# A change to a kernel

A Trainium2 kernel in Tile for eight cores. Each change is traced through the code before it is run; then its result is given, and at the end why.

## The inputs

From the reference program:

~~~python
D_MODEL = 1024
BATCH = 1
SEQ = 2048
DEPTH = 1
HEAD_DIM = 64
N_MIXERS = 4
GROUP_WIDTH = D_MODEL // N_MIXERS
GROUP_HEADS = GROUP_WIDTH // HEAD_DIM
CHUNK = 128
POOL_WINDOWS = (2, 4, 8, 16)
POOL_GROUPS = len(POOL_WINDOWS)
POOL_GROUP_DIM = GROUP_WIDTH // POOL_GROUPS
WINDOW = 128
SWA_Q_HEADS = GROUP_HEADS
SWA_KV_HEADS = 2
SWA_GROUP = SWA_Q_HEADS // SWA_KV_HEADS
SB_HEADS = GROUP_HEADS
SB_BLOCK = 128
N_BUCKETS = 32
MAX_DISTANCE = 128
D_FF = ((8 * D_MODEL // 3 + 255) // 256) * 256
EPS = 1e-6
IN_SIZES = (GROUP_WIDTH, GROUP_WIDTH, GROUP_WIDTH,
            GROUP_WIDTH, SWA_KV_HEADS * HEAD_DIM, SWA_KV_HEADS * HEAD_DIM,
            GROUP_WIDTH, GROUP_WIDTH, GROUP_WIDTH)
D_IN = sum(IN_SIZES)
kernel_name = "hybrid_parallel_headgroup_trunk"
_first_inputs = setup_float32
_narrow_inputs = setup_float32
~~~

## The kernel

This version passes the check below. Parts that the changes do not touch are left out, as marked.

~~~python
import math
import ml_dtypes
import numpy as np
from concourse import bass, mybir
from concourse.replica_groups import get_cc_xor_peer_info
BF = mybir.dt.bfloat16
F32 = mybir.dt.float32
F16 = mybir.dt.float16
AF = mybir.ActivationFunctionType
OP = mybir.AluOpType
AX = mybir.AxisListType
EPS = 1e-6
NEG = -1e30
WINS = (2, 4, 8, 16)
GROUPS = [list(range(8))]
def input_shard_spec():
    return {}
def _bucket(d):
    if d < 16:
        return d
    large = 16 + int(np.float32(np.log(np.float32(d) / np.float32(16.0))) / np.float32(math.log(8.0)) * np.float32(16))
    return min(large, 31)
def _tables():
    k = np.arange(128)
    ident = np.eye(128)
    anti = np.eye(128)[::-1]
    negu = -(k[:, None] >= k[None, :]).astype(np.float64)
    nego = -np.ones((128, 128))
    tril = (k[:, None] <= k[None, :]).astype(np.float64)
    c1 = np.concatenate([ident, anti, tril], axis=1)
    ch = np.concatenate([negu, nego], axis=1)
    wins = np.array([[WINS[2 * pr + p // 64] for p in range(128)] for pr in range(2)]).T[:, :, None]
    tok = np.arange(256)[None, None, :]
    c2 = []
    for c in range(8):
        i = np.arange(16)
        valid = k[:, None] < c + 8 * i[None, :]
        m = np.where(valid, 0.0, NEG)
        mm = np.tile(m, (1, 4))
        hz = np.full((128, 8), 0.0 if c == 0 else 1.0)
        inv = 1.0 / (np.minimum(tok + 1, wins) if c == 0 else wins + 0 * tok)
        neg = np.full((128, 8), NEG if c == 0 else 0.0)
        c2.append(np.concatenate([mm, hz, inv.reshape(128, 512), neg], axis=1))
    c2 = np.concatenate(c2, axis=0)
    oh = np.zeros((33, 384))
    for i in range(384):
        d = 255 - i
        if 0 <= d < 128:
            oh[_bucket(d), i] = 1.0
        else:
            oh[32, i] = NEG
    bf = ml_dtypes.bfloat16
    return c1.astype(bf), c2.astype(bf), oh.astype(bf), ch.astype(np.float16)
def kernel(tc, ins, outs):
    nc = tc.nc
    ds = bass.ds
    x = ins["x"][0]
    w_in = ins["w_in"][0].rearrange("(k p) n -> p k n", p=128)
# ... lines 59 to 62 left out
    c1d = nc.inline_tensor(c1n, name="tab1")
    c2d = nc.inline_tensor(c2n, name="tab2")
    ohd = nc.inline_tensor(ohn, name="tab3")
    chd = nc.inline_tensor(chn, name="tab4")
    pid = nc.partition_id()
    sb = tc.alloc_tile_pool(name="sb", bufs=1)
    ps = tc.alloc_tile_pool(name="ps", bufs=1, space=bass.MemoryType.PSUM)
    dr = tc.alloc_tile_pool(name="dr", bufs=1, space=bass.MemoryType.DRAM)
    V, A, GP, T, SY = nc.vector, nc.scalar, nc.gpsimd, nc.tensor, nc.sync
    cur = [0]
    def at(shape, dt, name, off=None, bufs=1):
        n = int(np.prod(shape[1:])) * (4 if dt == F32 else 2)
        n = (n + 63) // 64 * 64
        if off is None:
            off = cur[0]
            cur[0] += n * bufs
        def make():
            return sb.tile(list(shape), dt, name=name, tag=name, offset=off, bufs=bufs)
        return make() if bufs == 1 else make
    wo = at([128, 8, 1024], BF, "wo")
    xs = at([128, 2, 1024], BF, "xs")
    wk = at([128, 8, 256], BF, "wk", off=cur[0])
    wv = at([128, 8, 256], BF, "wv", off=cur[0] + 4096)
    x1 = at([128, 2, 1024], F32, "x1")
    ysend = at([128, 8, 6, 32], BF, "ysend")
    yrecv = at([128, 8, 6, 32], BF, "yrecv")
    yl = at([128, 6, 8, 32], BF, "yl")
    IDT = at([128, 128], BF, "IDT")
    C1 = at([128, 2 * 128], BF, "C1")
    CH = at([128, 256], F16, "CH")
    C2 = at([128, 520], BF, "C2")
    MK = at([128, 72], BF, "MK")
    gn = at([128, 32], F32, "gn")
    nfin = at([128, 1024], BF, "nfin")
    gffb = at([128, 1024], BF, "gffb")
    nhalf = at([128, 8], F32, "nhalf")
    junk = at([128, 1024], BF, "junk")
    jv = at([128, 256], BF, "jv")
    jk2 = at([128, 1024], BF, "jk2")
    small_off = cur[0]
    cur[0] += 64 * 56
    small_n = [0]
    def small(shape, name):
        o = small_off + 64 * small_n[0]
        small_n[0] += 1
        assert small_n[0] <= 56
        return sb.tile(list(shape), F32, name=name, tag=name, offset=o, bufs=1)
    ident = IDT[:]
    anti = C1[:, 0:128]
    tril = C1[:, 128:256]
    negU = CH[:, 0:128]
    negO = CH[:, 128:256]
    l0 = cur[0]
    xc = at([128, 3, 1024], BF, "xc")
    xhat = at([128, 1024], BF, "xhat", bufs=2)
    kmine = at([128, 512], BF, "kmine")
    vmine = at([128, 512], BF, "vmine")
    qmine = at([128, 8, 2, 32], BF, "qmine")
    qrecv = at([128, 8, 2, 32], BF, "qrecv")
# ... lines 122 to 125 left out
    Y = at([128, 2, 3, 256], F32, "Y")
    l1, cur[0] = cur[0], l0
    hT = at([128, 8, 256], BF, "hT")
    xh2 = at([128, 1024], BF, "xh2", bufs=2)
# ... lines 130 to 135 left out
    s0 = cur[0]
    kall = at([128, 8, 512], BF, "kall")
    vall = at([128, 8, 512], BF, "vall")
    steps = {0: list(range(7, -1, -1)), 1: list(range(15, -1, -1))}
    def lo_of(t, j):
        return max(16 * j - 128 * t, 0)
    spA = {(t, j): at([128, 4, 128 - lo_of(t, j)], F16, f"sp{t}_{j}") for t in (0, 1) for j in steps[t]}
    wz = [at([128, 4, 128], BF, f"wz{i}") for i in range(8)]
    qz = at([128, 4, 256], BF, "qz")
    Rb = at([128, 4, 128], F16, "Rb", bufs=5)
    s1 = cur[0]
    e0 = cur[0]
    wq = at([128, 8, 256], BF, "wq")
    wa = at([128, 8, 512], BF, "wa")
# ... lines 150 to 167 left out
    pw = at([128, 2, 128], BF, "pw")
    psc = at([128, 256], BF, "psc")
    Yn = at([128, 2, 3, 256], BF, "Yn")
    M2 = at([128, 4, 256], BF, "M2")
    M2b = at([128, 4, 256], BF, "M2b")
    G = at([128, 128], BF, "G")
    G2 = at([128, 128], BF, "G2")
    rb = at([128, 4], BF, "rb")
    oht = at([128, 384], BF, "oht")
    gsb = at([128, 384], BF, "gsb")
    snk = at([128, 4], BF, "snk")
    e1 = cur[0]
    LIM = 212800
    print("offs", s0, s1, e0, e1)
    assert e1 <= LIM, e1
    npre = (LIM - e0) // 8192
    post = [LIM // 64 * 64 - 8192 * (i + 1) for i in range((LIM - e1) // 8192)]
    places = post + [e0 + 8192 * i for i in range(npre - len(post))]
    places = places[:11]
    npre = len(places)
    later = [s0 + 22 * 2048 + 8192 * i for i in range((s1 - s0 - 22 * 2048) // 8192)]
    places += later[: 11 - len(places)]
    n10 = len(places)
    places += places[: 11 - len(places)]
    print("places", npre, n10, len(post))
    wg = [at([128, 8, 512], BF, f"wg{i}", off=places[i]) for i in range(11)]
    wd = at([128, 22, 1024], BF, "wd", off=s0)
    def mm(name, bank):
        return ps.tile([128, 512], F32, name=name, tag=f"{name}_{bank}", offset=2048 * bank, bufs=1)
    def tp(name, bank):
        return ps.tile([128, 8, 128], BF, name=name, tag=f"{name}_{bank}", offset=2048 * bank, bufs=1)
    xcv = x.rearrange("(b p) d -> b p d", p=128)
    xsv = x.rearrange("(i r) d -> r i d", r=8)
    def ld(dst, src):
        SY.dma_start(out=dst, in_=src)
    guard = tc.manual_schedule()
    guard.__enter__()
    warm = junk[:, 0:512]
    V.memset(warm, 0.0)
    V.memset(nhalf[:], -0.5)
    A.dma_start(out=IDT[:], in_=c1d[:, 0:128])
    for t in range(2):
        ld(xc[:, 1 + t, :], xcv[ds(2 * pid + t, 1)].rearrange("b p d -> p (b d)"))
    A.dma_start(out=G[0:8, :], in_=ins["norm_mix"][0].rearrange("(k p) -> k p", p=128))
    ld(wk[:], w_in[:, :, 1536:1792])
    ld(wq[:], w_in[:, :, 1280:1536])
    ld(xc[:, 0, :], xcv[ds((2 * pid + 15) % 16, 1)].rearrange("b p d -> p (b d)"))
    ld(MK[:], c2d[ds(pid * 128, 128), 0:72])
    ld(wa[:], w_in[:, :, 0:512])
    ld(wv[:], w_in[:, :, 1792:2048])
    A.activation(out=jk2[:, 0:8], in_=nhalf[:], func=AF.Gelu_apprx_tanh)
    GP.memset(rb[:], 1.0)
    GP.dma_start(out=rb[0:32, :], in_=ins["rel_bias"][:, :])
    GP.dma_start(out=oht[0:33, :], in_=ohd[:, :])
    GP.memset(pw[:], 0.0)
    for i in range(1, 8):
        GP.memset(wz[i][:, :, 0:16 * i], 0.0)
    GP.memset(vc[:, :, :, 64:65], 1.0)
    V.memset(qz[:], 0.0)
    V.memset(qcz[:], 0.0)
    ccx = tc.collective(replica_groups=GROUPS, shared_outs=[kall[:], qrecv[:], vall[:]], sems=3)
    cc = ccx.__enter__()
    pwarm = mm("pwarm", 5)
    for i in range(11):
        T.matmul(pwarm[:], lhsT=warm[:, 0:128], rhs=warm, start=True, stop=True)
    def rstd_of(ss, n, name):
        shp = list(ss.shape)
        r = small(shp, name)
        V.tensor_scalar(out=r[:], in0=ss, scalar1=1.0 / n, scalar2=EPS, op0=OP.mult, op1=OP.add)
        GP.tensor_tensor(out=r[:], in0=r[:], in1=nhalf[:, 0:shp[1]], op=OP.pow)
        return r
    gmix, gout, sgub = gn[:, 0:8], gn[:, 16:24], gn[:, 24:28]
    ssq = small([128, 3], "ssq")
    nrm = {}
    def norm_a(idx, src):
        sa = small([128, 2], f"sa{idx}")
        A.activation(out=jk2[:, 0:512], in_=src[:, 0:512], func=AF.Square, scale=1.0 / 32,
                     accum_out=sa[:, 0:1])
        V.scalar_tensor_tensor(out=junk[:, 512:1024], in0=src[:, 512:1024], scalar=1.0 / 1024, in1=src[:, 512:1024],
                               op0=OP.mult, op1=OP.mult, accum_out=sa[:, 1:2])
        r = small([128, 1], f"rin{idx}")
        V.tensor_scalar(out=r[:], in0=sa[:, 0:1], scalar1=sa[:, 1:2], scalar2=EPS, op0=OP.add, op1=OP.add)
        GP.tensor_tensor(out=r[:], in0=r[:], in1=nhalf[:, 0:1], op=OP.pow)
        nrm[idx] = r
    def norm_x(idx, src):
        xh = xhat()
        V.tensor_scalar(out=xh[:], in0=src, scalar1=nrm[idx][:, 0:1], scalar2=None, op0=OP.mult)
        nrm[idx] = xh
    def norm_t(idx, b0, b1):
        pa, pb = tp("xtp", b0), tp("xtp", b1)
        for k in range(8):
            T.transpose((pa if k < 5 else pb)[:, k, :], nrm[idx][:, k * 128:(k + 1) * 128], ident)
        nrm[idx] = pa, pb
    def norm_e(idx, dst, col):
        pa, pb = nrm[idx]
        for a, b in ((0, 3), (3, 5)):
            V.tensor_tensor(out=dst[:, a:b, col:col + 128], in0=pa[:, a:b, :],
                            in1=gmix[:, a:b].unsqueeze(2).broadcast_to([128, b - a, 128]), op=OP.mult)
        for k in range(5, 8):
            A.activation(out=dst[:, k, col:col + 128], in_=pb[:, k, :], func=AF.Copy, scale=gmix[:, k:k + 1])
# ... lines 268 to 271 left out
    V.tensor_copy(out=gn[:, 0:8], in_=gps[:, 0, 0:8])
# ... lines 273 to 277 left out
    norm_e(1, xTc, 256)
    pg = mm("pg", 5)
    T.matmul(pg[0:4, 0:384], lhsT=rb[0:33, :], rhs=oht[0:33, :], start=True, stop=True)
    norm_a(2, xc[:, 0, :])
    pks = [mm("pk", 3), mm("pk", 2)]
    for t in range(2):
        for m in range(2):
            for k in range(8):
                T.matmul(pks[m][:, t * 128:t * 128 + 128], lhsT=wk[:, k, m * 128:(m + 1) * 128],
                         rhs=xTc[:, k, 128 + 128 * t:256 + 128 * t], start=(k == 0), stop=(k == 7))
    A.copy(out=kmine[:, 0:256], in_=pks[0][:, 0:256])
    V.tensor_copy(out=kmine[:, 256:512], in_=pks[1][:, 0:256])
    V.tensor_copy(out=gsb[0:4, :], in_=pg[0:4, 0:384])
    for m in range(2):
        pq = mm("pq", 4 + m)
        for k in range(8):
            T.matmul(pq[:, 0:256], lhsT=wq[:, k, m * 128:(m + 1) * 128], rhs=xTc[:, k, 128:384],
                     start=(k == 0), stop=(k == 7))
        V.tensor_scalar(out=qmine[:, :, m, :], in0=pq[:, 0:256].rearrange("p (f s) -> p s f", s=8),
                        scalar1=0.125, scalar2=None, op0=OP.mult)
    norm_x(2, xc[:, 0, :])
    r0, r1, r2 = cc.sems
    i0 = cc.remote_dma_broadcast_einops(kall[:], kmine[:], remote_sem=r0, repeat="R p f -> S p R f")
    i1 = cc.remote_dma_broadcast_einops(
        qrecv[:].rearrange("p r c f -> p r (c f)"), qmine[:].rearrange("p s c f -> p s (c f)"), remote_sem=r1,
        rearrange="R p S f -> S p R f")
    GP.memset(wb[0:1, 0, 0:2], 0.0)
    cc.wait_inc(r0, i0, acquire=[kall[:]])
    cc.wait_inc(r1, i1, acquire=[qrecv[:]])
    for t in range(2):
        pu = mm("pu", 3 if t == 0 else 7)
        for k in range(8):
            T.matmul(pu[:], lhsT=xTc[:, k, 128 + 128 * t:256 + 128 * t], rhs=wa[:, k, :], start=(k == 0), stop=(k == 7))
        if t == 0:
            norm_t(2, 6, 1)
            norm_e(2, xTc, 0)
        A.activation(out=gu[:, t, :], in_=pu[:, 0:256], func=AF.Gelu_apprx_tanh)
        A.activation(out=gv[:, t].rearrange("p h d -> p (h d)"), in_=pu[:, 256:512], func=AF.Gelu_apprx_tanh)
    def v_proj(t):
        if t == 0:
            pvs.append(mm("pv", 6))
        pv = pvs[0]
        for k in range(8):
            T.matmul(pv[:, t * 256:t * 256 + 256], lhsT=xTc[:, k, 128 + 128 * t:256 + 128 * t], rhs=wv[:, k, :],
                     start=(k == 0), stop=(k == 7))
        V.tensor_copy(out=vmine[:, t * 256:t * 256 + 256], in_=pv[:, t * 256:t * 256 + 256])
    pvs = []
    def v_send():
        i2 = cc.remote_dma_broadcast_einops(vall[:], vmine[:], remote_sem=r2, repeat="R p f -> S p R f")
        GP.memset(wo[0:1, 0, 0:2], 0.0)
        cc.wait_inc(r2, i2, acquire=[vall[:]])
        ccx.__exit__(None, None, None)
        ld(wo[:], w_out)
        for t in range(2):
            ld(xs[:, t, :], xsv[ds(pid, 1), t * 128:(t + 1) * 128, :].rearrange("r i d -> i (r d)"))
        ld(gffb[:], ins["norm_ffn"][0].partition_broadcast(128))
        ld(nfin[:], ins["norm_final"][:].partition_broadcast(128))
        load_wg(0)
    gd = dr.tile([4, 384], BF, name="gd")
    ld(wb[:], w_in[:, :, 512:768])
    ld(wc[:], w_in[:, :, 768:1280])
    ld(gd[:], gsb[0:4, :])
    gap = gd[:]
    ld(C1[:], c1d[:, 128:384])
    ld(CH[:], chd[:, :])
    ld(G2[0:8, :], ins["mix_out_gain"][0].rearrange("(k p) -> k p", p=128))
    ld(G2[8:12, :], ins["sgu_b"][0])
    ld(swl[:], ins["sgu_w"][0].rearrange("h t s -> t h s"))
    ld(M2[:], bass.AP(gap.tensor, gap.offset, [[1, 128], [384, 4], [1, 256]]))
    ld(C2[:], c2d[ds(pid * 128, 128), 72:592])
    pwv = ins["pool_w"][0].rearrange("(pr gg) c d -> gg c pr d", gg=2)
    for g in range(2):
        ld(pw[64 * g:64 * g + 64, :, 64 * g:64 * g + 64], pwv[g])
    ld(psc[:], ins["pool_scale"][0].partition_broadcast(128))
    ld(snk[:], ins["swa_sinks"][0].partition_broadcast(128))
    def load_wg(p):
        ld(wg[p][:, :, 0:256], wgu[:, :, 256 * p:256 * p + 256])
        ld(wg[p][:, :, 256:512], wgu[:, :, 2816 + 256 * p:2816 + 256 * p + 256])
    held = {}
    def b_proj(pr):
        pp = mm("pp", 3 + pr)
        for k in range(8):
            T.matmul(pp[:, 0:272], lhsT=wb[:, k, pr * 128:pr * 128 + 128], rhs=xTc[:, k, 112:384],
                     start=(k == 0), stop=(k == 7))
        held["p", pr] = pp
    def b_ev(pr):
        A.copy(out=pT_[:, pr, :], in_=held["p", pr][:, 0:272])
    def b_pool():
        def add(out, a, b):
            GP.tensor_tensor(out=out, in0=a, in1=b, op=OP.add)
        GP.tensor_tensor(out=pT_[:, :, 0:16], in0=pT_[:, :, 0:16],
                         in1=MK[:, 64:65].unsqueeze(2).broadcast_to([128, 2, 16]), op=OP.mult)
        add(p2_[:, 1, 1:272], pT_[:, 1, 1:272], pT_[:, 1, 0:271])
        add(p4_[:, 3:272], p2_[:, 1, 3:272], p2_[:, 1, 1:270])
# ... lines 372 to 376 left out
        add(pf_[64:128, 0, :], p2_[64:128, 0, 16:272], p2_[64:128, 0, 14:270])
        GP.tensor_tensor(out=pf_[:], in0=pf_[:], in1=C2[:, 0:512].rearrange("p (a b) -> p a b", a=2), op=OP.mult)
        GP.tensor_tensor(out=ybT[:], in0=pf_[:], in1=pT_[:, :, 16:272], op=OP.subtract)
    def c_perm():
        wcv = wc[:, :, 0:256].rearrange("p k (kv g d) -> p k kv g d", kv=2, g=2)
        for g in range(2):
            V.tensor_copy(out=wcq[:, :, g, :].rearrange("p k (kv d) -> p k kv d", kv=2), in_=wcv[:, :, :, g, :])
    def c_projk():
        pkc = mm("pkc", 6)
        for k in range(8):
            T.matmul(pkc[:, 0:384], lhsT=wc[:, k, 256:384], rhs=xTc[:, k, :], start=(k == 0), stop=(k == 7))
        V.tensor_copy(out=kT[:], in_=pkc[:, 0:384])
    pvcs = []
    def c_projv(t):
        if t == 0:
            pvcs.append(mm("pvc", 5))
        pvc = pvcs[0]
        for k in range(8):
            T.matmul(pvc[:, t * 128:(t + 1) * 128], lhsT=xTc[:, k, 128 * t:128 * t + 128], rhs=wc[:, k, 384:512],
                     start=(k == 0), stop=(k == 7))
        if t == 2:
            V.tensor_copy(out=vc[:, :, :, 0:64], in_=pvc[:, 0:384].rearrange("p (t k d) -> p t k d", t=3, k=2))
    def c_projq(g):
        pqc = mm("pqc", 4 if g == 0 else 7)
        for k in range(8):
            T.matmul(pqc[:, 0:256], lhsT=wcq[:, k, g, :], rhs=xTc[:, k, 128:384], start=(k == 0), stop=(k == 7))
        held["q", g] = pqc
    def c_evq(g):
        pqc = held["q", g]
        for kv in range(2):
            r = 64 * kv
            if g == 0:
                V.tensor_scalar(out=qcz[r:r + 64, 2 * kv + g, :], in0=pqc[r:r + 64, 0:256], scalar1=0.125,
                                scalar2=None, op0=OP.mult)
            else:
                A.activation(out=qcz[r:r + 64, 2 * kv + g, :], in_=pqc[r:r + 64, 0:256], func=AF.Copy, scale=0.125)
    def a_norm():
        gv3 = gv[:].rearrange("p t h d -> p (t h) d")
        gs3 = gvs[:].rearrange("p t h d -> p (t h) d")
        mu = small([128, 8], "mu")
        V.tensor_reduce(out=mu[:], in_=gv3, axis=AX.X, op=OP.add)
        V.tensor_scalar(out=mu[:], in0=mu[:], scalar1=1.0 / 64, scalar2=None, op0=OP.mult)
        V.tensor_tensor(out=gv3, in0=gv3, in1=mu[:].unsqueeze(2).broadcast_to([128, 8, 64]), op=OP.subtract)
        V.tensor_tensor(out=gs3, in0=gv3, in1=gv3, op=OP.mult)
        var = small([128, 8], "var")
        V.tensor_reduce(out=var[:], in_=gs3, axis=AX.X, op=OP.add)
        arv.append(rstd_of(var[:], 64, "rv"))
    arv = []
    def a_scale():
        V.tensor_tensor(out=vn[:].rearrange("p t h d -> p (t h) d"), in0=gv[:].rearrange("p t h d -> p (t h) d"),
                        in1=arv[0][:].unsqueeze(2).broadcast_to([128, 8, 64]), op=OP.mult)
    def a_prep():
        pw_ = tp("swt", 1)
        T.transpose(pw_[:, 4, 0:12], G2[0:12, :], ident[0:12, 0:12])
        for h in range(4):
            T.transpose(pw_[:, h, :], swl[:, h, :], ident)
        V.tensor_copy(out=gn[:, 16:28], in_=pw_[:, 4, 0:12])
        V.tensor_tensor(out=wT[:], in0=pw_[:, 0:4, :], in1=tril.unsqueeze(1).broadcast_to([128, 4, 128]), op=OP.mult)
    def a_mix():
        pm = mm("pm", 1)
        for h in range(4):
            T.matmul(pm[:, h * 128:(h + 1) * 128], lhsT=wT[:, h, :], rhs=vn[:, :, h, :], start=(h == 0),
                     stop=(h == 3), skip_group_check=True)
        V.tensor_tensor(out=mixb[:].rearrange("p h t d -> p h (t d)"), in0=pm[:].rearrange("p (h n) -> p h n", h=4),
                        in1=sgub.unsqueeze(2).broadcast_to([128, 4, 128]), op=OP.add)
        for t in range(2):
            GP.tensor_tensor(out=Y[:, t, 0, :].rearrange("p (h d) -> p h d", h=4), in0=mixb[:, :, t, :],
                             in1=gu[:, t, :].rearrange("p (h d) -> p h d", h=4), op=OP.mult)
    def b_out():
        pyb = mm("pyb", 5)
        for t in range(2):
            for pr in range(2):
                T.matmul(pyb[:, t * 256 + pr * 128:t * 256 + pr * 128 + 128], lhsT=ybT[:, pr, t * 128:t * 128 + 128], rhs=pw[:, pr, :],
                         start=(t == 0 and pr == 0), stop=(t == 1 and pr == 1), skip_group_check=True)
        V.tensor_tensor(out=Y[:, :, 1, :], in0=pyb[:].rearrange("p (t n) -> p t n", t=2),
                        in1=psc[:].unsqueeze(1).broadcast_to([128, 2, 256]), op=OP.mult)
    snf = small([128, 4], "snf")
    negc = small([128, 1], "negc")
    def c_bias2():
        V.tensor_copy(out=negc[:], in_=C2[:, 512:513])
        V.tensor_scalar(out=M2b[:, :, 0:128], in0=M2[:, :, 0:128], scalar1=negc[:, 0:1], scalar2=None, op0=OP.add)
        V.tensor_copy(out=M2b[:, :, 128:256], in_=M2[:, :, 128:256])
        V.tensor_copy(out=snf[:], in_=snk[:])
    mxs, dens, pls, sds = {}, {}, {}, {}
    def c_logits(t):
        M = M2b if t == 0 else M2
        mx = small([128, 4], f"mx{t}")
        mxs[t] = mx
        for b in range(2):
            pl = mm("pl", (3 if t == 0 else 6) + b)
            pls[t, b] = pl
            for h in range(2):
                T.matmul(pl[:, h * 256:(h + 1) * 256], lhsT=qcz[:, 2 * b + h, t * 128:(t + 1) * 128],
                         rhs=kT[:, t * 128:t * 128 + 256], start=(h == 0), stop=False, skip_group_check=True)
            T.matmul(pl[:], lhsT=anti, rhs=M[:, 2 * b:2 * b + 2, :], start=False, stop=True, skip_group_check=True)
    def c_max(t):
        mx = mxs[t]
        for b in range(2):
            V.tensor_reduce(out=mx[:, 2 * b:2 * b + 2], in_=pls[t, b][:].rearrange("p (h k) -> p h k", h=2), axis=AX.X,
                            op=OP.max)
        V.tensor_tensor(out=mx[:], in0=mx[:], in1=snf[:], op=OP.max)
        sd = small([128, 4], f"sd{t}")
        sds[t] = sd
        V.tensor_tensor(out=sd[:], in0=snf[:], in1=mx[:], op=OP.subtract)
        V.tensor_scalar(out=mx[:], in0=mx[:], scalar1=-1.0, scalar2=None, op0=OP.mult)
    def c_exp(t, h):
        mx, sd = mxs[t], sds[t]
        A.activation(out=Pps[t][:, h, :], in_=pls[t, h // 2][:, (h % 2) * 256:(h % 2) * 256 + 256], func=AF.Exp,
                     bias=mx[:, h:h + 1])
        if h == 3:
            A.activation(out=sd[:], in_=sd[:], func=AF.Exp)
    def c_tr(t):
        b0 = 3 if t == 0 else 6
        ptp = [tp("ptp", b0), tp("ptp", b0 + 1)]
        for h in range(4):
            for b in range(2):
                T.transpose(ptp[h // 2][:, 2 * h + b, :], Pps[t][:, h, b * 128:(b + 1) * 128], ident)
        V.tensor_copy(out=PTs[t][:, 0:4, :], in_=ptp[0][:, 0:4, :])
        V.tensor_copy(out=PTs[t][:, 4:8, :], in_=ptp[1][:, 4:8, :])
    def c_pv(t):
        po = mm("po", 3 if t == 0 else 6)
        for h in range(4):
            for b in range(2):
                T.matmul(po[:, h * 65:(h + 1) * 65], lhsT=PTs[t][:, 2 * h + b, :],
                         rhs=vc[:, t + b, h // 2, :], start=(b == 0), stop=(b == 1))
        sd = sds[t]
        den = small([128, 4], f"den{t}")
        po3 = po[:, 0:260].rearrange("p (h d) -> p h d", h=4)
        V.tensor_tensor(out=den[:], in0=po3[:, :, 64], in1=sd[:], op=OP.add)
        V.reciprocal(out=den[:], in_=den[:])
        V.tensor_tensor(out=Y[:, t, 2, :].rearrange("p (h d) -> p h d", h=4),
                        in0=po3[:, :, 0:64],
                        in1=den[:].unsqueeze(2).broadcast_to([128, 4, 64]), op=OP.mult)
    ssy = small([128, 6], "ssy")
    yst = {}
    def y_sq(t, g):
        c = 2 * g + t
        if g < 2:
            A.activation(out=jk2[:, 0:256], in_=Y[:, t, g, :], func=AF.Square, accum_out=ssy[:, c:c + 1])
        else:
            V.scalar_tensor_tensor(out=jv[:], in0=Y[:, t, g, :], scalar=1.0, in1=Y[:, t, g, :], op0=OP.mult,
                                   op1=OP.mult, accum_out=ssy[:, c:c + 1])
    def y_rs(g0, g1):
        yst[g0] = rstd_of(ssy[:, 2 * g0:2 * g1], 256, f"ry{g0}")
    def y_scale(g0, *gs):
        for g in gs:
            r = yst[g0][:, 2 * (g - g0):2 * (g - g0) + 2]
            (GP if g == 0 else V).tensor_tensor(out=Yn[:, :, g, :], in0=Y[:, :, g, :], in1=r.unsqueeze(2).broadcast_to([128, 2, 256]),
                            op=OP.mult)
    def y_tr(g0, g1, b0, b1):
        n = 2 * (g1 - g0)
        ps_ = [tp("pyt", b0), tp("pyt", b1)]
        for t in range(2):
            for c in range(n):
                T.transpose(ps_[t][:, c, :], Yn[:, t, g0 + c // 2, (c % 2) * 128:(c % 2) * 128 + 128], ident)
        V.tensor_tensor(
            out=ysend[:, :, 2 * g0:2 * g1, 0:16].rearrange("p s c m -> p c s m"),
            in0=ps_[0][:, 0:n, :].rearrange("p c (m s) -> p c s m", s=8),
            in1=gout[:, 2 * g0:2 * g1].unsqueeze(2).unsqueeze(3).broadcast_to([128, n, 8, 16]), op=OP.mult)
        for c in range(n):
            A.activation(out=ysend[:, :, 2 * g0 + c, 16:32], in_=ps_[1][:, c, :].rearrange("p (m s) -> p s m", s=8),
                         func=AF.Copy, scale=gout[:, 2 * g0 + c:2 * g0 + c + 1])
    def y_send():
        with tc.collective(replica_groups=GROUPS, shared_outs=[yrecv[:]], sems=1) as cc:
            (rs,) = cc.sems
            inc = cc.remote_dma_broadcast_einops(
                yrecv[:].rearrange("p r c f -> p r (c f)"), ysend[:].rearrange("p s c f -> p s (c f)"), remote_sem=rs,
                rearrange="R p S f -> S p R f")
            cc.wait_inc(rs, inc, acquire=[yrecv[:]])
        for p in range(2, npre):
            GP.memset(wg[p][0:1, 0, 0:2], 0.0)
        for p in range(2, npre):
            load_wg(p)
    ylv = yl[:].rearrange("p c r f -> p c (r f)")
    def y_unpack():
        V.tensor_copy(out=yl[:], in_=yrecv[:].rearrange("p r c f -> p c r f"))
    pxs = {}
    def x_mm(t, n):
        px = mm("px", 3 + n)
        for c in range(6):
            T.matmul(px[:], lhsT=ylv[:, c, 128 * t:128 * t + 128], rhs=wo[:, c, n * 512:(n + 1) * 512],
                     start=(c == 0), stop=(c == 5))
        pxs[t, n] = px
    def x_add(t, n):
        V.tensor_tensor(out=x1[:, t, n * 512:(n + 1) * 512], in0=pxs[t, n][:], in1=xs[:, t, n * 512:(n + 1) * 512],
                        op=OP.add)
    def x_pre(t, n):
        x_mm(t, n)
        x_add(t, n)
    def kt(j, m):
        return kall[:, j // 2, m * 256 + (j % 2) * 128:m * 256 + (j % 2) * 128 + 128]
    def vt(j, h):
        o = (j % 2) * 256 + h * 64
        return vall[:, j // 2, o:o + 64]
    seq = [(0, j) for j in steps[0]] + [(1, j) for j in steps[1]]
    zs = {}
    def z_into(z4, t, j, last):
        lo = lo_of(t, j)
        diag = j >= 8 * t
        for m in range(2):
            T.matmul(z4[:, 2 * m:2 * m + 2, lo:128], lhsT=kt(j, m),
                     rhs=qz[:, 2 * m:2 * m + 2, 128 * t + lo:128 * t + 128],
                     start=(m == 0), stop=(last and m == 1 and not diag), skip_group_check=True)
        if diag:
            T.matmul(z4[:, :, lo:lo + 16], lhsT=ident, rhs=MK[:, 0:64], start=False, stop=last, skip_group_check=True)
    def z_mm(i):
        pz = mm("pz", (0, 1, 2, 5)[i % 4] if i < 12 else i % 3)
        z4 = pz[:].rearrange("p (h n) -> p h n", h=4)
        z_into(z4, *seq1[i], True)
        zs[i] = z4
    def z_act(i):
        t, j = seq1[i]
        lo = lo_of(t, j)
        A.activation(out=spA[t, j][:], in_=zs[i][:, :, lo:128], func=AF.Softplus)
    seq1 = [(0, 7), (1, 15), (0, 6), (1, 14), (0, 5), (1, 13), (0, 4), (1, 12), (0, 3), (1, 11), (0, 2), (1, 0), (1, 1),
            (0, 1), (1, 2), (1, 3), (1, 4), (1, 10), (1, 5), (0, 0), (1, 6), (1, 9), (1, 7), (1, 8)]
    assert sorted(seq1) == sorted(seq)
    for h in range(4):
        m, r = h // 2, 64 * (h % 2)
        V.tensor_copy(out=qz[r:r + 64, h, :].rearrange("p (r f) -> p r f", r=8), in_=qrecv[r:r + 64, :, m, :])
    for nz in range(3):
        z_mm(nz)
    nz = 3
    v_proj(0)
    v_proj(1)
    a_norm()
    v_send()
    Rs, ws, pws = {}, {}, {}
    def rr(i):
        t, j = seq[i]
        if j == steps[t][0]:
            return
        tp_, jp = seq[i - 1]
        lo, top = lo_of(t, jp), steps[t][0]
        sp = spA[t, jp]
        Rn = Rb()
        if jp == top:
            V.tensor_copy(out=Rn[:, :, lo:128], in_=sp[:])
        else:
            l2 = lo_of(t, jp + 1)
            if l2 > lo:
                V.tensor_copy(out=Rn[:, :, lo:l2], in_=sp[:, :, 0:l2 - lo])
            V.tensor_tensor(out=Rn[:, :, l2:128], in0=Rs[i - 1][:, :, l2:128], in1=sp[:, :, l2 - lo:], op=OP.add)
        Rs[i] = Rn
    fill1 = {
        3: [lambda: b_proj(0)], 5: [lambda: b_proj(1), c_perm], 6: [lambda: b_ev(0)], 7: [c_projk],
        8: [lambda: b_ev(1), b_pool], 9: [lambda: c_projq(0), lambda: c_evq(0)],
        11: [lambda: c_projq(1), c_bias2], 13: [lambda: c_evq(1)],
        14: [lambda: c_logits(0), lambda: c_max(0)], 16: [lambda: c_logits(1), lambda: c_max(1), a_scale],
        20: [lambda: rr(0), lambda: rr(1), lambda: rr(2), lambda: rr(3)],
        23: [lambda: c_projv(0), lambda: c_projv(1), lambda: c_projv(2), a_prep],
    }
    for i in range(len(seq1)):
        while nz < len(seq1) and nz <= i + (3 if nz < 12 else 2):
            z_mm(nz)
            nz += 1
        z_act(i)
        for f in fill1.get(i, []):
            f()
    load_wg(1)
    pacc = mm("pacc", 2)
    def w_mm(i):
        t, j = seq[i]
        lo, top = lo_of(t, j), steps[t][0]
        pz = mm("pw", (2, 0, 5, 0, 1, 0, 1)[i] if i < 7 else (0, 1, 5)[(i - 7) % 3])
        z4 = pz[:].rearrange("p (h n) -> p h n", h=4)
        z_into(z4, t, j, False)
        T.matmul(z4[:, :, lo:128], lhsT=negU, rhs=spA[t, j][:], start=False, stop=(j == top), skip_group_check=True)
        if j < top:
            l2 = lo_of(t, j + 1)
            T.matmul(z4[:, :, l2:128], lhsT=negO, rhs=Rs[i][:, :, l2:128], start=False, stop=True,
                     skip_group_check=True)
        pws[i] = z4
    def w_act(i):
        t, j = seq[i]
        lo = lo_of(t, j)
        w = wz[j % 8]
        A.activation(out=w[:, :, lo:128], in_=pws[i][:, :, lo:128], func=AF.Exp)
        ws[i] = w
    def w_pv(i):
        t, j = seq[i]
        for h in range(4):
            T.matmul(pacc[:, t * 256 + h * 64:t * 256 + h * 64 + 64], lhsT=ws[i][:, h, :], rhs=vt(j, h),
                     start=(i == 0 and h == 0), stop=(j == 0), skip_group_check=True)
    ss1 = small([128, 8], "ss1")
    fst = {}
    def fin_y(t):
        fst["yd"] = yd()
        A.copy(out=fst["yd"][:], in_=pacc[:, t * 256:t * 256 + 256])
    def fin_q(t):
        A.activation(out=jk2[:, 0:256], in_=pacc[:, t * 256:t * 256 + 256], func=AF.Square, accum_out=ss1[:, t:t + 1])
    def fin_a(t):
        ydt = fst["yd"]
        pt2 = tp("pt2", 6)
        for c in range(2):
            T.transpose(pt2[:, c, :], ydt[:, c * 128:(c + 1) * 128], ident)
        ydT_ = ydT()
        V.tensor_tensor(out=ydT_[:], in0=pt2[:, 0:2, :], in1=gout[:, 6:8].unsqueeze(2).broadcast_to([128, 2, 128]),
                        op=OP.mult)
        fst[t] = (rstd_of(ss1[:, t:t + 1], 256, f"ryd{t}"), ydT_)
    def fin_b(t):
        r, ydT_ = fst[t]
        for n in range(2):
            px = mm("px2", 3 + n)
            for c in range(2):
                T.matmul(px[:], lhsT=ydT_[:, c, :], rhs=wo[:, 6 + c, n * 512:(n + 1) * 512], start=(c == 0),
                         stop=(c == 1))
            xv = x1[:, t, n * 512:(n + 1) * 512]
            V.scalar_tensor_tensor(out=xv, in0=px[:], scalar=r[:, 0:1], in1=xv, op0=OP.mult, op1=OP.add)
            if n == 0:
                A.activation(out=junk[:, 0:512], in_=xv, func=AF.Square, scale=1.0 / 32,
                             accum_out=ss1[:, 2 + 2 * t:3 + 2 * t])
            else:
                V.scalar_tensor_tensor(out=junk[:, 512:1024], in0=xv, scalar=1.0 / 1024, in1=xv, op0=OP.mult,
                                       op1=OP.mult, accum_out=ss1[:, 3 + 2 * t:4 + 2 * t])
        r = small([128, 1], f"rf{t}")
        V.tensor_scalar(out=r[:], in0=ss1[:, 2 + 2 * t:3 + 2 * t], scalar1=ss1[:, 3 + 2 * t:4 + 2 * t], scalar2=EPS,
                        op0=OP.add, op1=OP.add)
        GP.tensor_tensor(out=r[:], in0=r[:], in1=nhalf[:, 0:1], op=OP.pow)
        fst[t] = r
    def fin_c(t):
        r = fst[t]
        xh = xh2()
        for n in range(2):
            V.scalar_tensor_tensor(out=xh[:, n * 512:(n + 1) * 512], in0=x1[:, t, n * 512:(n + 1) * 512],
                                   scalar=r[:, 0:1], in1=gffb[:, n * 512:(n + 1) * 512], op0=OP.mult, op1=OP.mult)
        fst[t] = xh
    def fin_d(t):
        xh = fst[t]
        pa, pb = tp("htp", 7), tp("htp", 6)
        for k in range(8):
            T.transpose((pa if k < 4 else pb)[:, k, :], xh[:, k * 128:(k + 1) * 128], ident)
        A.copy(out=hT[:, 0:4, t * 128:(t + 1) * 128], in_=pa[:, 0:4, :])
        V.tensor_copy(out=hT[:, 4:8, t * 128:(t + 1) * 128], in_=pb[:, 4:8, :])
    pre2 = {}
    fill2 = {
        0: [lambda: c_exp(0, 0)], 1: [lambda: c_exp(0, 1), lambda: c_exp(0, 2), a_mix],
        2: [lambda: c_exp(0, 3), lambda: c_exp(1, 0)], 3: [lambda: c_tr(0), lambda: c_exp(1, 1), lambda: c_exp(1, 2)],
        4: [b_out, lambda: c_exp(1, 3), lambda: y_sq(0, 0)],
        5: [lambda: c_pv(0), lambda: y_sq(1, 0)],
        6: [lambda: c_tr(1), lambda: y_sq(0, 1), lambda: y_sq(1, 1), lambda: y_rs(0, 2)],
        7: [lambda: y_sq(0, 2)], 8: [lambda: c_pv(1), lambda: y_scale(0, 0), lambda: y_sq(1, 2), lambda: y_rs(2, 3)], 9: [lambda: y_scale(0, 1)],
        11: [lambda: y_scale(2, 2)], 12: [ lambda: fin_y(0)],
        13: [lambda: y_tr(0, 2, 4, 3)], 14: [lambda: y_tr(2, 3, 7, 6), y_send],
        16: [lambda: fin_q(0)], 17: [lambda: fin_a(0)], 18: [y_unpack], 19: [lambda: x_pre(0, 0), lambda: x_pre(0, 1)],
        20: [lambda: fin_b(0)], 21: [lambda: fin_c(0)], 23: [lambda: x_mm(1, 0), lambda: x_add(1, 0)],
    }
    for i in range(len(seq)):
        if i + 4 < len(seq):
            rr(i + 4)
        w_mm(i)
        if i >= 2:
            w_pv(i - 2)
        w_act(i)
        for f in fill2.get(i, []):
            f()
    fin_d(0)
    w_pv(len(seq) - 2)
    w_pv(len(seq) - 1)
    fin_y(1)
    fin_q(1)
    A.activation(out=jk2[:, 0:8], in_=nhalf[:], func=AF.Silu)
    x_mm(1, 1)
    x_add(1, 1)
    for p in range(npre, n10):
        load_wg(p)
    for p in range(2):
        ld(wd[:, 11 * p:11 * p + 11, :], wdn[:, 11 * p:11 * p + 11, :])
    def gate_up(f, pf, c0, c1):
        for s in range(2):
            for k in range(8):
                o = s * 256 + (f % 2) * 128
                T.matmul(pf[:, s * 256 + c0:s * 256 + c1], lhsT=wg[f // 2][:, k, o:o + 128], rhs=hT[:, k, c0:c1],
                         start=(k == 0), stop=(k == 7))
    def act_mul(f, pf, c0=0, c1=256):
        sl = silu()
        A.activation(out=sl[:, c0:c1], in_=pf[:, c0:c1], func=AF.Silu)
        V.tensor_tensor(out=hff[:, f, c0:c1], in0=sl[:, c0:c1], in1=pf[:, 256 + c0:256 + c1], op=OP.mult)
    F0 = 6
    pairs = []
    def pair_new(f, c0, bank):
        pf = mm("pf", bank)
        pairs.append((f, c0, pf[:].rearrange("p (c s n) -> p c s n", c=2, s=2)))
    def pair_mm(c):
        f, c0, p4 = pairs[-1]
        for si in range(2):
            for k in range(8):
                o = si * 256 + c * 128
                T.matmul(p4[:, c, si, :], lhsT=wg[f // 2][:, k, o:o + 128], rhs=hT[:, k, c0:c0 + 128],
                         start=(k == 0), stop=(k == 7))
    def pair_act():
        f, c0, p4 = pairs.pop(0)
        sl = silu()
        slv = sl[:].rearrange("p (c n) -> p c n", c=2)
        A.activation(out=slv, in_=p4[:, :, 0, :], func=AF.Silu)
        V.tensor_tensor(out=hff[:, f:f + 2, c0:c0 + 128], in0=slv, in1=p4[:, :, 1, :], op=OP.mult)
# ... lines 773 to 828 left out
        o1 = t * 128 + p1
# ... lines 830 to 842 left out
        V.tensor_tensor(out=ssf[:, 2:3], in0=ssf[:, 0:1], in1=ssf[:, 1:2], op=OP.add)
# ... lines 844 to 904 left out
~~~

## The check

Each version is built for the chip and then run in the instruction-level simulator with its race detector on. The run must end, and the outputs must be finite and agree with the reference within bounds. A version can fail by a data race, a semaphore race, a deadlock, NaN or inf, wrong values, a read of memory that it has not written, or a refusal by the build. The simulator fills memory that was never written with NaN and refuses most reads of bytes that still belong to an earlier tile. Tile gives a tile its slot at its first write; tiles of one tag take their slots in the order in which the code first writes them, while other ready work may be reordered; a deadlock over slots is found when the kernel is built. The race detector takes semaphore waits and drains, with what follows from them, as order. Queue order serves between TensorE's matmuls and transposes, except in the row-tile case below; on another engine it does not order a compute instruction's write after an earlier compute instruction's read, whatever the distance. It also counts as data races, when nothing orders them, two engines on one PSUM bank and 32-partition quadrant, reads included; two matmuls from different row tiles of one tiling mode into one bank and quadrant; and two Pool instructions in which different Q7 cores both read or both write the same 16 partitions, the cores being counted from each operand's start partition. A wait on an engine's compute instruction covers its earlier compute instructions. Most reads of SBUF or PSUM bytes last written under another tensor's name are refused, padding included.

## Change 1, to the kernel above

~~~diff
--- before.py
+++ after.py
@@ -40,7 +40,13 @@
         hz = np.full((128, 8), 0.0 if c == 0 else 1.0)
         inv = 1.0 / (np.minimum(tok + 1, wins) if c == 0 else wins + 0 * tok)
         neg = np.full((128, 8), NEG if c == 0 else 0.0)
-        c2.append(np.concatenate([mm, hz, inv.reshape(128, 512), neg], axis=1))
+        sel = np.zeros((128, 16))
+        for r in range(128):
+            g, half = r % 16, r % 64
+            for q in range(16):
+                j = 2 * (q // 4) + q % 2
+                sel[r, q] = 1.0 if half < 32 and (g == 0 or j < g <= 8) else 0.0
+        c2.append(np.concatenate([mm, hz, sel, inv.reshape(128, 512), neg], axis=1))
     c2 = np.concatenate(c2, axis=0)
     oh = np.zeros((33, 384))
     for i in range(384):
@@ -91,7 +97,7 @@
     C1 = at([128, 2 * 128], BF, "C1")
     CH = at([128, 256], F16, "CH")
     C2 = at([128, 520], BF, "C2")
-    MK = at([128, 72], BF, "MK")
+    MK = at([128, 88], BF, "MK")
     gn = at([128, 32], F32, "gn")
     nfin = at([128, 1024], BF, "nfin")
     gffb = at([128, 1024], BF, "gffb")
@@ -177,6 +183,9 @@
     gsb = at([128, 384], BF, "gsb")
     snk = at([128, 4], BF, "snk")
     e1 = cur[0]
+    qx = at([128, 4, 128], BF, "qx", off=l0 + 6144)
+    CS = at([128, 2, 128], BF, "CS", off=l0 + 7168)
+    kx = [at([128, 4, 512], BF, "kxe", off=e0 + 65536), at([128, 4, 512], BF, "kxo", off=l0)]
     LIM = 212800
     print("offs", s0, s1, e0, e1)
     assert e1 <= LIM, e1
@@ -212,7 +221,7 @@
     ld(wk[:], w_in[:, :, 1536:1792])
     ld(wq[:], w_in[:, :, 1280:1536])
     ld(xc[:, 0, :], xcv[ds((2 * pid + 15) % 16, 1)].rearrange("b p d -> p (b d)"))
-    ld(MK[:], c2d[ds(pid * 128, 128), 0:72])
+    ld(MK[:], c2d[ds(pid * 128, 128), 0:88])
     ld(wa[:], w_in[:, :, 0:512])
     ld(wv[:], w_in[:, :, 1792:2048])
     A.activation(out=jk2[:, 0:8], in_=nhalf[:], func=AF.Gelu_apprx_tanh)
@@ -320,8 +329,15 @@
         for k in range(8):
             T.matmul(pv[:, t * 256:t * 256 + 256], lhsT=xTc[:, k, 128 + 128 * t:256 + 128 * t], rhs=wv[:, k, :],
                      start=(k == 0), stop=(k == 7))
-        V.tensor_copy(out=vmine[:, t * 256:t * 256 + 256], in_=pv[:, t * 256:t * 256 + 256])
+        if t == 1:
+            V.tensor_copy(out=vmine[:], in_=pv[:])
     pvs = []
+    def cs_sel():
+        GP.memset(CS[:], 0.0)
+        for e in range(2):
+            r = 64 - 64 * e
+            GP.tensor_copy(out=kx[e][r:r + 64].rearrange("p r (a n) -> p (r a) n", n=128),
+                           in_=MK[r:r + 64, 72:88].unsqueeze(2).broadcast_to([64, 16, 128]))
     def v_send():
         i2 = cc.remote_dma_broadcast_einops(vall[:], vmine[:], remote_sem=r2, repeat="R p f -> S p R f")
         GP.memset(wo[0:1, 0, 0:2], 0.0)
@@ -344,7 +360,7 @@
     ld(G2[8:12, :], ins["sgu_b"][0])
     ld(swl[:], ins["sgu_w"][0].rearrange("h t s -> t h s"))
     ld(M2[:], bass.AP(gap.tensor, gap.offset, [[1, 128], [384, 4], [1, 256]]))
-    ld(C2[:], c2d[ds(pid * 128, 128), 72:592])
+    ld(C2[:], c2d[ds(pid * 128, 128), 88:608])
     pwv = ins["pool_w"][0].rearrange("(pr gg) c d -> gg c pr d", gg=2)
     for g in range(2):
         ld(pw[64 * g:64 * g + 64, :, 64 * g:64 * g + 64], pwv[g])
@@ -495,6 +511,7 @@
         V.tensor_copy(out=PTs[t][:, 4:8, :], in_=ptp[1][:, 4:8, :])
     def c_pv(t):
         po = mm("po", 3 if t == 0 else 6)
+        held["po"] = po
         for h in range(4):
             for b in range(2):
                 T.matmul(po[:, h * 65:(h + 1) * 65], lhsT=PTs[t][:, 2 * h + b, :],
@@ -525,16 +542,18 @@
                             op=OP.mult)
     def y_tr(g0, g1, b0, b1):
         n = 2 * (g1 - g0)
-        ps_ = [tp("pyt", b0), tp("pyt", b1)]
+        ps_ = [tp("pyt", b0)]
+        ps_.append(tp("pyt", b1) if b1 != b0 else ps_[0])
+        o1 = n if b1 == b0 else 0
         for t in range(2):
             for c in range(n):
-                T.transpose(ps_[t][:, c, :], Yn[:, t, g0 + c // 2, (c % 2) * 128:(c % 2) * 128 + 128], ident)
+                T.transpose(ps_[t][:, t * o1 + c, :], Yn[:, t, g0 + c // 2, (c % 2) * 128:(c % 2) * 128 + 128], ident)
         V.tensor_tensor(
             out=ysend[:, :, 2 * g0:2 * g1, 0:16].rearrange("p s c m -> p c s m"),
             in0=ps_[0][:, 0:n, :].rearrange("p c (m s) -> p c s m", s=8),
             in1=gout[:, 2 * g0:2 * g1].unsqueeze(2).unsqueeze(3).broadcast_to([128, n, 8, 16]), op=OP.mult)
         for c in range(n):
-            A.activation(out=ysend[:, :, 2 * g0 + c, 16:32], in_=ps_[1][:, c, :].rearrange("p (m s) -> p s m", s=8),
+            A.activation(out=ysend[:, :, 2 * g0 + c, 16:32], in_=ps_[1][:, o1 + c, :].rearrange("p (m s) -> p s m", s=8),
                          func=AF.Copy, scale=gout[:, 2 * g0 + c:2 * g0 + c + 1])
     def y_send():
         with tc.collective(replica_groups=GROUPS, shared_outs=[yrecv[:]], sems=1) as cc:
@@ -597,6 +616,7 @@
     for nz in range(3):
         z_mm(nz)
     nz = 3
+    cs_sel()
     v_proj(0)
     v_proj(1)
     a_norm()
@@ -610,6 +630,8 @@
         lo, top = lo_of(t, jp), steps[t][0]
         sp = spA[t, jp]
         Rn = Rb()
+        if i == NS - 1:
+            GP.memset(Rn[:, :, 0:16], 0.0)
         if jp == top:
             V.tensor_copy(out=Rn[:, :, lo:128], in_=sp[:])
         else:
@@ -618,9 +640,55 @@
                 V.tensor_copy(out=Rn[:, :, lo:l2], in_=sp[:, :, 0:l2 - lo])
             V.tensor_tensor(out=Rn[:, :, l2:128], in0=Rs[i - 1][:, :, l2:128], in1=sp[:, :, l2 - lo:], op=OP.add)
         Rs[i] = Rn
+    NS = 16
+    CS5 = CS[:].rearrange("p m (e c) -> p m e c", e=2)
+    pcs = {}
+    def cs_keys(e):
+        V.tensor_copy(out=kx[e][64 * e:64 * e + 64], in_=kall[64 * e:64 * e + 64, 0:4, :])
+    def cs_q():
+        for e in range(2):
+            r = 64 * e
+            GP.tensor_copy(out=qx[r:r + 64].rearrange("p (m e) n -> p m e n", e=2)[:, :, e, :],
+                          in_=qz[r:r + 64, :, 128:256].rearrange("p (m e) n -> p m e n", e=2)[:, :, e, :])
+    def cs_mm(view, g, src):
+        for h in range(4):
+            T.matmul(view[:, h // 2, 1 - h % 2, g:g + 1], lhsT=src[:, h, :], rhs=negO[:, 0:1], start=True, stop=True,
+                     skip_group_check=True)
+    def cs_ev(view, g0, g1):
+        V.tensor_copy(out=CS5[:, :, :, g0:g1], in_=view[:, :, :, g0:g1])
+        V.tensor_tensor(out=CS5[:, :, :, 16 + g0:16 + g1], in0=view[:, :, :, g0:g1], in1=CS5[:, :, :, g0:g1],
+                        op=OP.subtract)
+    def cs_view(p):
+        return p.rearrange("p (m e g) -> p m e g", m=2, e=2)
+    def cs_early():
+        view = cs_view(pvcs[0][:, 384:448])
+        for g in range(1, 5):
+            cs_mm(view, g, spA[1, g])
+        cs_ev(view, 1, 5)
+    def cs_mid(g):
+        if g == 5:
+            pcs[0] = held["po"][:, 384:448]
+        cs_mm(cs_view(pcs[0]), g, spA[1, g])
+        if g == 8:
+            cs_ev(cs_view(pcs[0]), 5, 9)
+    def cs_last():
+        view = cs_view(mm("pcs", 7)[:, 0:64])
+        cs_mm(view, 0, Rs[NS - 1])
+        cs_ev(view, 0, 1)
+    def cs_tr():
+        pt = tp("pct", 7)
+        for m in range(2):
+            T.transpose(pt[:, m, :], CS[:, m, :], ident)
+        for e in range(2):
+            r = 64 - 64 * e
+            out = qx[r:r + 64].rearrange("p (m e) n -> p m e n", e=2)[:, :, e, :]
+            if e:
+                A.copy(out=out, in_=pt[r:r + 64, 0:2, :])
+            else:
+                V.tensor_copy(out=out, in_=pt[r:r + 64, 0:2, :])
     fill1 = {
-        3: [lambda: b_proj(0)], 5: [lambda: b_proj(1), c_perm], 6: [lambda: b_ev(0)], 7: [c_projk],
-        8: [lambda: b_ev(1), b_pool], 9: [lambda: c_projq(0), lambda: c_evq(0)],
+        3: [lambda: b_proj(0)], 5: [lambda: b_proj(1), c_perm], 6: [lambda: b_ev(0), lambda: cs_keys(0)], 7: [c_projk, lambda: cs_keys(1)],
+        8: [lambda: b_ev(1), b_pool, cs_q], 9: [lambda: c_projq(0), lambda: c_evq(0)],
         11: [lambda: c_projq(1), c_bias2], 13: [lambda: c_evq(1)],
         14: [lambda: c_logits(0), lambda: c_max(0)], 16: [lambda: c_logits(1), lambda: c_max(1), a_scale],
         20: [lambda: rr(0), lambda: rr(1), lambda: rr(2), lambda: rr(3)],
@@ -640,6 +708,14 @@
         lo, top = lo_of(t, j), steps[t][0]
         pz = mm("pw", (2, 0, 5, 0, 1, 0, 1)[i] if i < 7 else (0, 1, 5)[(i - 7) % 3])
         z4 = pz[:].rearrange("p (h n) -> p h n", h=4)
+        if i >= NS:
+            T.matmul(z4[:], lhsT=negU, rhs=spA[t, j][:], start=True, stop=False, skip_group_check=True)
+            for h in range(4):
+                o = (h // 2) * 256 + (j % 2) * 128
+                T.matmul(z4[:, h, :], lhsT=kx[h % 2][:, j // 2, o:o + 128], rhs=qx[:, h, :], start=False,
+                         stop=(h == 3), skip_group_check=True)
+            pws[i] = z4
+            return
         z_into(z4, t, j, False)
         T.matmul(z4[:, :, lo:128], lhsT=negU, rhs=spA[t, j][:], start=False, stop=(j == top), skip_group_check=True)
         if j < top:
@@ -677,7 +753,7 @@
     def fin_b(t):
         r, ydT_ = fst[t]
         for n in range(2):
-            px = mm("px2", 3 + n)
+            px = mm("px2", 7 - n)
             for c in range(2):
                 T.matmul(px[:], lhsT=ydT_[:, c, :], rhs=wo[:, 6 + c, n * 512:(n + 1) * 512], start=(c == 0),
                          stop=(c == 1))
@@ -710,19 +786,19 @@
         V.tensor_copy(out=hT[:, 4:8, t * 128:(t + 1) * 128], in_=pb[:, 4:8, :])
     pre2 = {}
     fill2 = {
-        0: [lambda: c_exp(0, 0)], 1: [lambda: c_exp(0, 1), lambda: c_exp(0, 2), a_mix],
+        0: [lambda: c_exp(0, 0), cs_early], 1: [lambda: c_exp(0, 1), lambda: c_exp(0, 2), a_mix],
         2: [lambda: c_exp(0, 3), lambda: c_exp(1, 0)], 3: [lambda: c_tr(0), lambda: c_exp(1, 1), lambda: c_exp(1, 2)],
         4: [b_out, lambda: c_exp(1, 3), lambda: y_sq(0, 0)],
-        5: [lambda: c_pv(0), lambda: y_sq(1, 0)],
+        5: [lambda: c_pv(0), lambda: y_sq(1, 0), lambda: cs_mid(5), lambda: cs_mid(6), lambda: cs_mid(7), lambda: cs_mid(8)],
         6: [lambda: c_tr(1), lambda: y_sq(0, 1), lambda: y_sq(1, 1), lambda: y_rs(0, 2)],
         7: [lambda: y_sq(0, 2)], 8: [lambda: c_pv(1), lambda: y_scale(0, 0), lambda: y_sq(1, 2), lambda: y_rs(2, 3)], 9: [lambda: y_scale(0, 1)],
-        11: [lambda: y_scale(2, 2)], 12: [ lambda: fin_y(0)],
-        13: [lambda: y_tr(0, 2, 4, 3)], 14: [lambda: y_tr(2, 3, 7, 6), y_send],
-        16: [lambda: fin_q(0)], 17: [lambda: fin_a(0)], 18: [y_unpack], 19: [lambda: x_pre(0, 0), lambda: x_pre(0, 1)],
-        20: [lambda: fin_b(0)], 21: [lambda: fin_c(0)], 23: [lambda: x_mm(1, 0), lambda: x_add(1, 0)],
+        11: [lambda: y_scale(2, 2)], 10: [lambda: fin_y(0)], 12: [cs_last],
+        13: [cs_tr, lambda: y_tr(0, 2, 4, 3)], 14: [lambda: y_tr(2, 3, 6, 6), y_send],
+        16: [lambda: fin_q(0)], 17: [lambda: fin_a(0)], 18: [y_unpack], 19: [lambda: x_pre(0, 0), lambda: x_pre(0, 1), lambda: fin_b(0)],
+        21: [lambda: fin_c(0)], 23: [lambda: x_mm(1, 0), lambda: x_add(1, 0)],
     }
     for i in range(len(seq)):
-        if i + 4 < len(seq):
+        if i + 4 < NS:
             rr(i + 4)
         w_mm(i)
         if i >= 2:
~~~

### Trace

1. The diff, in order.
- `_tables`: 16 `sel` columns are added after `hz`, so a table row grows from 592 to 608 columns.
- `MK` goes from 72 to 88 columns; its load takes 0:88, and `C2` takes 88:608.
- New tiles: `qx` at l0+6144, `CS` at l0+7168, `kxe` at e0+65536, `kxo` at l0.
- `v_proj`: one evacuation into `vmine`, at t=1.
- `cs_sel`: Pool writes `CS` and halves of `kx`.
- `c_pv` keeps `po`; `y_tr` can use one bank.
- `rr`: a memset at i=15; no `rr` from 16 on.
- `cs_*` helpers: V, A, Pool and PE, in spare columns of banks 5 and 3, then bank 7.
- `w_mm` for i>=16: one `negU` matmul plus four per-head matmuls.
- `fin_b` moves to banks 7 and 6; `fill1` and `fill2` are re-timed.

2. Table columns. 64 (`mm`) + 8 (`hz`) + 16 + 512 + 8 = 608. `MK[:, 72:88]` is `sel`, and `MK[:, 64:65]` is still `hz`. `C2` receives 520 columns with `neg` at 512. `MK` takes 144 bytes before and 176 after, both rounded to 192, so no later offset moves.

3. Does the new algebra equal the old? `seq[8]` is (1,15), `seq[15]` is (1,8), `seq[16]` is (1,7) and `seq[23]` is (1,0). The old term for block j is `negO` times the sum of sp over blocks j+1..15. `Rs[15]` adds sp(1,9) to `Rs[14]`, so it holds blocks 9..15. The new form uses g=0 for `Rs[15]` and g=1..8 for `spA[1, g]`. `sel` is one for `g == 0 or j < g <= 8`. At j=7 that is g=0 and 8; at j=3, g=0 and 4..8; at j=0, g=0 and 1..8. The sums match, and `negO[:, 0:1]` supplies the minus sign.

4. Index order of `sel`. `"p r (a n) -> p (r a) n"` gives q=4r+a, with a=2m+j%2 and r=j//2. The table uses `j = 2 * (q // 4) + q % 2`. For q=6: r=1, a=2, m=1, j=2; the formula gives 2. The matmul slice `o = (h // 2) * 256 + (j % 2) * 128` agrees.

5. Halves of the contraction. Head 0 has its q in rows 0:64 and its sums at `1 - h % 2` = 1, so they land in transposed rows 64:128. `cs_tr` with e=0 has r=64 and copies `pt[64:128]` into heads 0 and 2 of `qx`. `kx[0]` has keys in rows 0:64 and `sel` in 64:128. Head 1 mirrors this. Within a half, rows 0..15 hold the bf16 value, 16..31 the residual and 32..63 zero; `sel` repeats over `r % 16` while half<32. Two bf16 terms keep about 16 bits: a sum near 600 is off by a few thousandths. The values close.

6. Is every byte written first? `CS[:]` is zeroed whole; `cs_ev` covers g 1..4, 5..8 and 0. Each `cs_mm` writes all four (m,e) columns of its g before the evacuation reads them. `kx[e]` gets one half from `cs_sel` and one from `cs_keys`. `qx` gets one from `cs_q` and one from `cs_tr` at 13, ahead of `w_mm(16)`. `Rs[15]` has columns 0:16 from `GP.memset`, 16:32 from the copy and 32:128 from the add. `cs_last` runs at 12, while `rr(15)` runs at i=11, so all are present.

7. Overlays. `xc` is l0..l0+6144 and `xhat` slot 0 is l0+6144..l0+8192. The three `xhat` tiles take slots 0, 1, 0; the last is read by `norm_t(2)`, ahead of `cs_sel`. `xc` was last read by `norm_x(2)`. Afterwards `hT` covers `kxo` from `fin_d(0)`, which is after the loop. `xh2` slot 0 is l0+4096..l0+6144, written at 21, and touches neither `kxo` nor `qx`; slot 1 is first taken by the next `xh2` tile, past the printed loop's `fin_c(0)`.

8. Does `kxe` collide with `wg`? `load_wg(0)` and `load_wg(1)` are early and `y_send` handles p from 2 on; there is one `post` place: 204608. s1-s0 = 16384+17408+8192+2048+5120 = 49152, so `later` is empty. With nine places, the other eight end exactly at e0+65536, where `kxe` starts; that needs e0 above 130880, and 4096 bytes fit below 204608 if e0 is at most 134976. With eleven places `kxe` would sit under a `wg` written at step 14 and would block. e0 and e1 depend on left-out declarations; the printed lines show no collision.

9. PSUM banks. `cs_early` writes columns 384:448 of `pvc` in bank 5; the next tile there is `pw` at i=2. `cs_mid` uses the same columns of `po` in bank 3, next taken by `y_tr` at 13. Could `start=True` spoil a sum? It clears has_written bits for the bank, per the Trainium skill on PSUM, but every `cs_mm` is a single overwriting matmul and the neighbouring groups are finished. Bank 7: `cs_last` at 12, `cs_tr` at 13, `fin_b` at 19. Bank 6: `y_tr` at 14, `pt2` at 17, `px2` at 19. All lifetimes follow one another. In one-bank `y_tr`, V reads columns 0:2 and A reads 2:4 of one tile; Tile serializes engines on a bank within a tensor. Banks around `fin_b(1)` are in left-out lines.

10. `w_mm(16)`: `spA[1, 7]` is [128,4,128] with lo=0, so the `negU` matmul fills `z4` and sets the bits; the head matmuls accumulate. j<8 has no diagonal mask for t=1. For i<16 `Rs` still exists: `i + 4 < NS` reaches 15.

11. Pool. `cs_sel` memsets `CS` over 128 partitions, then copies to `kx[0][64:128]`, counting cores from partition 64. Different cores then write partitions 64..127 in two instructions with no data dependence. `cs_q` likewise writes `qx[64:128]` after `b_pool`'s full-width `ybT`. Is this the Pool race? The bytes are disjoint: `CS`, `kx` and `qx` are separate, and `MK` columns 64 and 72:88 do not meet. The hazard the Trainium skill describes is one core reading bytes that another wrote. Read strictly by partitions, the check's rule would still count these pairs, and no printed wait orders them. This stays open.

12. Remaining places. `vmine` is written whole from `pv` before `v_send`. `fin_y(0)` at 10 follows `w_pv(7)`, issued at i=9, so `pacc[:, 0:256]` is complete; where `yd` lies is left out. `V.tensor_tensor` in `cs_ev` has one PSUM input. `cs_tr` reads PSUM on A and V only, and Pool touches SBUF alone.

13. Weighing. Arithmetic, first writes, banks and visible overlays close. The riskiest new accesses are the Pool copies starting at partition 64, of which only the disjoint bytes can be said, and `kxe` at e0+65536, which fits eight 8192-byte places below it. Neither is shown to fail, so a pass is forecast, with the Pool pairs as the likeliest miss.

Verdict before the run: it passes the check (chance of passing: 57 in 100).

### Result

The version passed the check.

## Why change 1 passed

A near version read memory that it had not written, or went out of bounds:

~~~text
concourse.bass_interp.WorkerFailure: Worker process crashed during simulation: 2 (exit code 1), 3 (exit code 1), 4 (exit code 1), 5 (exit code 1), 6 (exit code 1), 8 (exit code 1)
Worker 2 raised RuntimeError: Attempt to read data for sbuf tensor Rb_1019 (id: 160) accessed memory that's partially uninitialized
(The other workers' errors are in this exception's `raised`, and on stderr.)
~~~

From that version to this one:

~~~diff
--- before.py
+++ after.py
@@ -631,4 +631,6 @@
         sp = spA[t, jp]
         Rn = Rb()
+        if i == NS - 1:
+            GP.memset(Rn[:, :, 0:16], 0.0)
         if jp == top:
             V.tensor_copy(out=Rn[:, :, lo:128], in_=sp[:])
~~~

The version most easily broke at `Rs[NS - 1]`. In the old `w_mm` an `Rs` tile was read only from `l2` on: `rhs=Rs[i][:, :, l2:128]`. The new `cs_last` calls `cs_mm(view, 0, Rs[NS - 1])`, whose `lhsT=src[:, h, :]` takes all 128 columns.

At i=15, `rr` has (t, jp) = (1, 9). `lo_of(1, 9)` is 144-128 = 16 and `lo_of(1, 10)` is 32. The copy fills columns 16:32 and the add fills 32:128, so neither writes columns 0:16 of that `Rb` tile.

`GP.memset(Rn[:, :, 0:16], 0.0)`, under `if i == NS - 1`, supplies them. Zero is also the right value: blocks 9 to 15 contribute nothing to the first 16 query columns.

The near version differs only by lacking these two lines. Its message, a read of `Rb_1019` that "accessed memory that's partially uninitialized", names the `Rb` pool tag; the reader is most likely the `cs_last` matmul, since the printed older reads start at `l2`. The deciding rule, no read of unwritten bytes, comes from the check and the message. The other sources, `spA[1, g]` for g 1 to 8, start at lo=0 and are written whole by `z_act`.

On a chip. No chip run of this version is shown, and a pass in the simulator leaves that open.

The trace in hindsight. The forecast was right. Step 6 decided it: it split `Rs[15]` into columns 0:16, 16:32 and 32:128 and named the memset. Step 13 ranked other accesses as riskiest, though the near version failed at the one step 6 closed.

Step 8 rested on left-out sizes, and step 12 on the left-out `yd`. The pass settles, for the simulator, the Pool pairs of step 11 and the `kxe` overlay.

To carry over. When a new reader takes the full width of a tile that earlier readers sliced from an offset, list the columns each writer fills and check that the remainder is written with the value the new sum needs.
